# A change to a kernel

A Trainium2 kernel in raw Bass. Each change is traced through the code before it is run; then its result is given, and at the end why.

## The inputs

From the reference program:

~~~python
D_MODEL = 1024
BATCH = 1
SEQ = 512
DEPTH = 2
CHUNK = 64
ROPE_THETA = 10000.0
EPS = 1e-6
NEG = -1e30
N_BRANCH = 3
A_HEADS = 8
A_KV_HEADS = 2
A_HEAD_DIM = 64
A_WINDOW = 128
A_WIN_CHUNKS = A_WINDOW // CHUNK
A_WIDTH = A_HEADS * A_HEAD_DIM
A_KV_WIDTH = A_KV_HEADS * A_HEAD_DIM
B_HEADS = 4
B_KEY_DIM = 64
B_VAL_DIM = 128
B_GATE_RANK = 16
B_GATE_TAU = 16.0
B_KW = B_HEADS * B_KEY_DIM
B_WIDTH = B_HEADS * B_VAL_DIM
C_HEADS = 8
C_Q_RANK = 256
C_KV_RANK = 128
C_NOPE = 64
C_ROPE = 32
C_V = 64
C_WIDTH = C_HEADS * C_V
Q_BLOCK = 128
IN_SIZES = (
    A_WIDTH, A_KV_WIDTH, A_KV_WIDTH, A_WIDTH,
    B_KW, B_KW, B_WIDTH, B_GATE_RANK, B_WIDTH,
    C_Q_RANK, C_KV_RANK, C_ROPE, C_WIDTH,
    N_BRANCH * D_MODEL,
)
IN_WIDTH = sum(IN_SIZES)
kernel_name = "hybrid_swa_gla_mla_gated_merge"
_drawn_inputs = setup_inputs
def setup_inputs(seed: int = 0) -> dict:
    key = jax.random.key(seed)
    ks = jax.random.split(key, 18)
    f32 = jnp.float32
    def nrm(k, shape, scale):
        return jax.random.normal(k, shape, f32) * scale
    return {
        "x": nrm(ks[0], (BATCH, SEQ, D_MODEL), 1.0),
        "norm_g": 1.0 + nrm(ks[1], (DEPTH, D_MODEL), 0.02),
        "w_in": nrm(ks[2], (DEPTH, D_MODEL, IN_WIDTH), D_MODEL ** -0.5),
        "a_sinks": nrm(ks[3], (DEPTH, A_HEADS), 0.5),
        "w_oa": nrm(ks[4], (DEPTH, A_WIDTH, D_MODEL), A_WIDTH ** -0.5),
        "w_alpha": nrm(ks[5], (DEPTH, B_GATE_RANK, B_KW), B_GATE_RANK ** -0.5),
        "b_alpha": nrm(ks[6], (DEPTH, B_KW), 0.1),
        "b_head_g": 1.0 + nrm(ks[7], (DEPTH, B_VAL_DIM), 0.02),
        "w_ob": nrm(ks[8], (DEPTH, B_WIDTH, D_MODEL), B_WIDTH ** -0.5),
        "cq_g": 1.0 + nrm(ks[9], (DEPTH, C_Q_RANK), 0.02),
        "w_uq": nrm(ks[10], (DEPTH, C_Q_RANK, C_HEADS * (C_NOPE + C_ROPE)), C_Q_RANK ** -0.5),
        "ckv_g": 1.0 + nrm(ks[11], (DEPTH, C_KV_RANK), 0.02),
        "w_ukv": nrm(ks[12], (DEPTH, C_KV_RANK, C_HEADS * (C_NOPE + C_V)), C_KV_RANK ** -0.5),
        "w_oc": nrm(ks[13], (DEPTH, C_WIDTH, D_MODEL), C_WIDTH ** -0.5),
        "w_out": nrm(ks[14], (DEPTH, D_MODEL, D_MODEL), D_MODEL ** -0.5),
        "final_g": 1.0 + nrm(ks[15], (D_MODEL,), 0.02),
    }
def setup_inputs(seed=0):
    import zlib
    import numpy as np
    out = dict(_drawn_inputs(seed))
    spreads = {}
    factors = {'norm_g': 2.807,
     'a_sinks': 64.0,
     'b_alpha': 2.679,
     'b_head_g': 6.168,
     'cq_g': 8.0,
     'ckv_g': 8.0,
     'final_g': 8.214}
    for name, (base, spread) in spreads.items():
        noise = np.random.default_rng([zlib.crc32(name.encode()), seed]).standard_normal(out[name].shape)
        drawn = base * np.exp(spread * noise) if base else spread * noise
        out[name] = __import__('jax').numpy.asarray(drawn.astype(out[name].dtype))
    for name, factor in factors.items():
        out[name] = (out[name] * factor).astype(out[name].dtype)
    return out
~~~

## The kernel

This version passes the check below. Parts that the changes do not touch are left out, as marked.

~~~python
from contextlib import ExitStack
import numpy as np
import concourse.bass as bass
from concourse import mybir
F32 = mybir.dt.float32
F32R = mybir.dt.float32r
ALU = mybir.AluOpType
ACT = mybir.ActivationFunctionType
AX_X = mybir.AxisListType.X
DEPTH, D, S, CHUNK, P = 2, 1024, 512, 64, 128
EPS, NEG = 1e-6, -1e30
KT = D // P
TT = S // P
NC = S // CHUNK
A_HEADS, A_KV, A_DH = 8, 2, 64
GROUP = A_HEADS // A_KV
B_HEADS, B_DK, B_DV, B_RANK, B_TAU = 4, 64, 128, 16, 16.0
C_HEADS, C_QR, C_KVR, C_NOPE, C_ROPE, C_V = 8, 256, 128, 64, 32, 64
C_DH = C_NOPE + C_ROPE
A_SCALE, C_SCALE = A_DH ** -0.5, C_DH ** -0.5
BR = 512 // P
PX, PY = 0, 1
PQA = 2
PN1 = 6
PQB = 10
PCQ, PCKV = 12, 14
PN2 = 15
PG = [19, 35, 54]
PM = [23, 39, 58]
PO = [31, 50, 66]
PUKV, PUQ = 47, 48
PW = 70
PIECES = 78
RAW, HL = 3, 3
LATE = 4
WARM = 8
def outputs_of(p):
    if PN1 <= p < PN1 + 4 or PN2 <= p < PN2 + 4:
        return 0
    if any(o <= p < o + 4 for o in PO):
        return 2
    return {PUKV: 8, PUQ: 3, PUQ + 1: 3}.get(p, 1)
def first_output(p):
    return sum(outputs_of(q) for q in range(p))
def signals_before(p):
    return sum(max(outputs_of(q), 1) for q in range(p))
def gate_index(p):
    for b in range(3):
        if PG[b] <= p < PG[b] + 4:
            return b, p - PG[b]
        if PM[b] <= p < PM[b] + 8:
            return b, 4 + p - PM[b]
    return None
def make_schedule():
    todo = [("split_x", 0)]
    def piece(*ps):
        for p in ps:
            for q in range(4):
                todo.append(("quarter", 4 * p + q))
    def step(*names):
        for name, i in names:
            todo.append((name, i))
    piece(PX)
    step(("rms", 0))
    piece(PY)
    step(("rope_k", 0))
    piece(PQA)
    step(("rstd_nat", 0))
    piece(PQA + 1, PQA + 2)
    step(("gla_gate", 0))
    piece(PQA + 3)
    step(("gla_gate", 1))
    piece(PN1, PN1 + 1)
    step(("gla_decay", 0))
    piece(PN1 + 2)
    step(("gla_decay", 1), ("gla_end", 0))
    piece(PN1 + 3, PQB, PQB + 1, PCQ, PCQ + 1, PCKV, PN2)
    step(("latent", 0))
    piece(PN2 + 1)
    step(("latent_norm", 0), ("latent", 1), ("latent_hi", 0))
    piece(PN2 + 2)
    step(("latent_norm", 1), ("latent_lo", 0), ("latent_hi", 1))
    piece(PN2 + 3)
    g, m = PG[0], PM[0]
    piece(g)
    step(("latent_lo", 1), ("tanh", 0), ("gla_state", 0), ("gla_state", 1))
    piece(g + 1)
    step(("tanh", 1), ("silu", 0), ("gla_state", 2), ("gla_state", 3))
    piece(g + 2)
    step(("tanh", 2), ("silu", 1))
    piece(g + 3)
    step(("tanh", 3), ("silu", 2), ("gla_read", 0), ("gla_read", 1), ("gla_read", 2), ("gla_read", 3))
    piece(m)
    step(("silu", 3))
    for h in range(B_HEADS + 1):
        if h < B_HEADS:
            step(("gla_norm", h))
        quarters_of = [("quarter", 4 * (m + 1 + h) + q) for q in range(4)]
        todo.extend(quarters_of[:3])
        if h < B_HEADS:
            step(("gla_out", h))
        step(quarters_of[3])
        if h < B_HEADS:
            step(("gla_hi", h))
        if h >= 1:
            step(("gla_lo", h - 1))
    step(*(("tanh", 4 + j) for j in range(6)))
    piece(m + 6)
    step(("tanh", 10))
    piece(m + 7)
    step(("tanh", 11))
    def quarters(n):
        for _ in range(min(n, len(fill))):
            q = fill.pop(0)
            todo.append(("quarter", q))
            g = gate_index(q // 4)
            if q % 4 == 3 and g is not None:
                b, j = g
                todo.append(("tanh", 12 * b + j))
                if 1 <= j <= BR:
                    todo.append(("silu", BR * b + j - 1))
    fill = [4 * p + q for p in [*range(PO[0], PO[0] + 4), *range(PG[1], PG[1] + 12)] for q in range(4)]
    na = TT * A_KV
    quarters(28)
    for s in range(na + 3):
        y, last = divmod(s - 3, A_KV)
        if s >= 3:
            todo.append(("value_a", s - 3))
        if 2 <= s < na + 2:
            todo.append(("turn", s - 2))
        if s < na:
            todo.append(("score_a", s))
        quarters(1)
        if y >= 1 and last == 0:
            todo.append(("y_lo", y - 1))
        if y >= 0 and last:
            todo.append(("turn_y", y))
        quarters(1)
        if y >= 0 and last:
            todo.append(("y_hi", y))
    quarters(len(fill))
    todo.append(("y_lo", TT - 1))
    piece(PUKV, PUQ, PUQ + 1, *range(PO[1], PO[1] + 4))
    fill = [4 * p + q for p in range(PG[2], PG[2] + 12) for q in range(4)]
    nc_ = TT * C_HEADS
    quarters(10)
    for i in range(nc_ + 3):
        if i >= 3:
            todo.append(("value_c", i - 3))
        if 2 <= i < nc_ + 2:
            todo.append(("turn", na + i - 2))
        if i < nc_:
            todo.append(("score_c", i))
        if i not in (12, 14):
            quarters(1)
        y, h = divmod(i - 3 + 1, C_HEADS)
        if y >= 1 and h < 3:
            todo.append((("turn_y", "y_hi", "y_lo")[h], TT + y - 1))
    quarters(1)
    todo.append(("y_hi", 2 * TT - 1))
    quarters(len(fill))
    todo.append(("y_lo", 2 * TT - 1))
    piece(*range(PO[2], PO[2] + 4), *range(PW, PW + KT))
    return todo
SCHEDULE = make_schedule()
AUX = [s for s in SCHEDULE if s[0] in ("rms", "rstd_nat", "gla_gate", "gla_decay", "gla_end", "latent",
                                       "gla_norm", "turn_y")]
G_X, G_BH, G_CQ, G_CKV, SINKS = 0, 8, 9, 11, 12
PARAMS = 20
ONES, IDENT, LATER, MEMBER = 0, 128, 256, 384
CONSTS = 386
class Signal:
    def __init__(self, ctx, nc, name, per_layer, before=0):
        self.sem = ctx.enter_context(nc.semaphore(name))
        self.per_layer, self.before = per_layer, before
    def at(self, layer, n):
        assert n > 0 or self.before > 0, "a wait on a register's value needs it above zero"
        return layer * self.per_layer + (self.before + max(n, 1 - self.before))
def build_hybrid_trunk(nc, x_t, pieces, params, alpha, tables, consts, final_g, out_t, k_rope_dram, q_rope_dram):
    with ExitStack() as ctx:
        def sb(name, shape, dt=F32):
            return ctx.enter_context(nc.sbuf_tensor(name, shape, dt))
        def sig(name, per_layer, before=0):
            return Signal(ctx, nc, name, per_layer, before)
        xt = sb("xt", [P, KT, S])
        act_hi = sb("act_hi", [P, KT, S], F32R)
        act_lo = sb("act_lo", [P, KT, S], F32R)
        raw = sb("raw", [P, RAW, 1024])
        w_hi = sb("w_hi", [P, HL, 1024], F32R)
        w_lo = sb("w_lo", [P, HL, 1024], F32R)
        gates = sb("gates", [P, 12, S])
        merged = sb("merged", [P, KT, S])
        y_hi = sb("y_hi", [P, BR, S], F32R)
        y_lo = sb("y_lo", [P, BR, S], F32R)
        bank_g = sb("bank_g", [P, 4096])
        bank_a = sb("bank_a", [P, 6144])
        lat_hi = sb("lat_hi", [P, 3, S], F32R)
        lat_lo = sb("lat_lo", [P, 3, S], F32R)
        rope = sb("rope", [P, 4, S])
        rstd = sb("rstd", [P, S])
        work = sb("work", [P, 4, S])
# ... lines 202 to 243 left out
        ring = [ctx.enter_context(nc.psum_tensor(f"ring{i}", [P, S], F32)) for i in range(3)]
        nat = [ctx.enter_context(nc.psum_tensor(f"nat{i}", [P, S], F32)) for i in range(4)]
        aux = ctx.enter_context(nc.psum_tensor("aux", [P, S], F32))
# ... lines 247 to 251 left out
        hi_split, lo_split = sig("hi_split", PIECES), sig("lo_split", PIECES)
        proj_done = sig("proj_done", signals_before(PIECES), HL + 1)
        proj_free = sig("proj_free", first_output(PIECES), KT)
        par_set = sig("par_set", 2)
        x_hi, x_lo = sig("x_hi", KT), sig("x_lo", KT)
        x_sq, x_acc = sig("x_sq", KT, KT - LATE), sig("x_acc", KT, KT - LATE)
        warm_set = sig("warm_set", 0)
        act_used = sig("act_used", 3, 3)
# ... lines 260 to 291 left out
        DVE_TILES = 6
        def attention_of(step):
            if step < TT * A_KV:
                return "a", step // A_KV, step % A_KV, step // A_KV
            c = step - TT * A_KV
            return "c", c // C_HEADS, c % C_HEADS, TT + c // C_HEADS
        LN_EXP = "natural_log_exp_and_others"
        SETUP = 16 * 4
# ... lines 300 to 318 left out
        def _(pool):
            with pool.Fori(0, DEPTH * PIECES // RAW) as group:
                for i in range(RAW):
                    pool.wait_ge(hi_split.sem, group * RAW + (i + 1))
                    nc.gpsimd.tensor_tensor(w_lo[:, i, :], raw[:, i, :], w_hi[:, i, :].bitcast(F32),
                                            ALU.subtract).then_inc(lo_split.sem, 1)
            pool.wait_ge(rstd_set.sem, rstd_set.at(DEPTH, 1))
            for j in range(DVE_TILES, KT):
                pool.wait_ge(gained.sem, j + 1)
                nc.gpsimd.tensor_tensor(gates[:, j, :], gates[:, j, :], rstd[:, :], ALU.mult).then_inc(scaled_pool.sem, 1)
        @block.tensor
        def _(pe):
            def project(layer, quarter):
                p, part = divmod(quarter, 4)
                slot = p % HL
                whi, wlo = w_hi[:, slot, :], w_lo[:, slot, :]
                if part == 0:
# ... lines 336 to 350 left out
                for n in range(lo, hi):
# ... lines 352 to 390 left out
                    if p == PX:
                        pe.wait_ge(x_lo.sem, x_lo.at(layer, k + 1))
                    elif p == PW:
                        pe.wait_ge(merge_lo.sem, merge_lo.at(layer, k + 1))
                    elif p == PUKV and n == 0:
                        pe.wait_ge(lat_lo_set.sem, lat_lo_set.at(layer, 3))
                    elif p in PO and n == 0:
                        pe.wait_ge(y_lo_set.sem, y_lo_set.at(layer, BR * (PO.index(p) + 1)))
                    for i, (stationary, moving) in enumerate(ops):
                        mm = pe.matmul(dst, stationary, moving, start=start and i == 0, stop=stop and i == 2)
                    if done:
                        mm.then_inc(proj_done.sem, 1)
                if p == PIECES - 1 and part < 3:
                    mm.then_inc(act_used.sem, 1)
            def aux_bank(layer, u):
                pe.wait_ge(aux_free.sem, aux_free.at(layer, u))
            pe.wait_ge(warm_set.sem, 1)
            for _ in range(WARM):
                pe.matmul(aux[:, 0:256], o_rstd[:, 0:P], o_rstd[:, 0:256], start=True, stop=True)
            pe.sem_inc(proj_done.sem, proj_done.before)
            pe.sem_inc(act_used.sem, act_used.before)
            with pe.Fori(0, DEPTH) as layer:
                u = 0
                for name, i in SCHEDULE:
                    if name == "quarter":
                        project(layer, i)
                        continue
                    if (name, i) == ("rms", 0):
                        aux_bank(layer, u)
                        pe.wait_ge(setup_loaded.sem, SETUP)
                        pe.wait_ge(x_acc.sem, x_acc.at(layer, LATE))
                        mm = pe.matmul(aux[:, :], ones, sq_sum, start=True, stop=True)
                    elif name == "rstd_nat":
                        aux_bank(layer, u)
                        pe.wait_ge(rstd_set.sem, rstd_set.at(layer, 1))
                        for t in range(TT):
                            mm = pe.transpose(aux[:, t * P:(t + 1) * P], rstd[:, t * P:(t + 1) * P], ident)
                    elif name == "gla_gate":
                        aux_bank(layer, u)
                        pe.wait_ge(proj_free.sem, proj_free.at(layer, first_output(PX) + 1))
                        for t in range(2):
                            ts = slice((2 * i + t) * P, (2 * i + t + 1) * P)
                            mm = pe.matmul(aux[:, t * 256:(t + 1) * 256], ab1[96:96 + B_RANK + 1, ts],
                                           w_alpha[96:96 + B_RANK + 1, :], start=True, stop=True)
                    elif name == "gla_decay":
                        aux_bank(layer, u)
                        for t in range(2):
                            mm = pe.matmul(aux[:, t * 256:(t + 1) * 256], later, log_a[:, 2 * i + t, :],
                                           start=True, stop=True)
                    elif name == "gla_end":
                        aux_bank(layer, u)
                        for j in range(2):
                            for t in range(TT):
                                mm = pe.matmul(aux[:, j * NC + 2 * t:j * NC + 2 * t + 2],
                                               log_a[:, t, j * P:(j + 1) * P], member, start=True, stop=True)
                    elif name == "latent":
                        aux_bank(layer, u)
                        if i == 0:
                            pe.wait_ge(lat_acc.sem, lat_acc.at(layer, 1))
                        else:
                            pe.wait_ge(lat_sq.sem, lat_sq.at(layer, 3))
                        mm = pe.matmul(aux[:, :], ones, sq_sum if i == 0 else sq[0], start=True, stop=True)
                    elif name == "gla_state":
                        ready, n = (nat_free, 8) if i < 2 else (state_set, 4 * (i - 1))
                        value = pe.snap(ready.at(layer, n))
                        pe.lower_val(value)
                        pe.wait_ge(setup_loaded.sem, SETUP)
                        pe.wait_ge(ready.sem, value)
                        bank = nat[i % 2]
                        for c in range(2):
                            rows = slice(CHUNK * c, CHUNK * (c + 1))
                            bank = nat[2 * (i % 2) + c]
                            for h in range(B_HEADS):
                                half = slice(64 * (h % 2), 64 * (h % 2) + 64)
                                col = (h // 2) * P
                                mm = pe.matmul(bank[half, col:col + P], k_dec[rows, i, h * B_DK:(h + 1) * B_DK],
                                               v_b[rows, i, h * B_DV:(h + 1) * B_DV], start=True, stop=True)
                        mm.then_inc(state_in.sem, 1)
                    elif name == "gla_read":
                        if i == 0:
                            pe.wait_ge(state_set.sem, state_set.at(layer, 2 * NC))
                        half = slice(64 * (i % 2), 64 * (i % 2) + 64)
                        for c in range(NC):
                            cs = slice(CHUNK * c, CHUNK * (c + 1))
                            mm = pe.matmul(nat[i][:, cs], state[half, c, i // 2, :], q_b[half, i // 2, cs],
                                           start=True, stop=True)
                        mm.then_inc(read_done.sem, 1)
                    elif name == "gla_norm":
                        aux_bank(layer, u)
                        pe.wait_ge(read_sq.sem, read_sq.at(layer, i + 1))
                        mm = pe.matmul(aux[:, :], ones, o_sq[i % 2], start=True, stop=True)
                    elif name == "score_a":
                        qt, g = divmod(i, A_KV)
                        ready, n = (read_norm, B_HEADS) if i < 2 else (exp_done, i - 1)
                        value = pe.snap(ready.at(layer, n))
                        pe.lower_val(value)
                        pe.wait_ge(setup_loaded.sem, SETUP)
                        pe.wait_ge(ready.sem, value)
                        bank = nat[i % 2]
                        for hh in range(GROUP):
                            h = g * GROUP + hh
                            for c in range(2):
                                q0 = qt * P + c * CHUNK
                                k0, skip = (q0 - CHUNK, 0) if q0 else (0, CHUNK)
                                mm = pe.matmul(bank[c * 64:c * 64 + 64, hh * P + skip:(hh + 1) * P],
                                               q_a[:, h, q0:q0 + CHUNK],
                                               k_a[:, g, k0:q0 + CHUNK], start=True, stop=True)
                        mm.then_inc(scores_done.sem, 1)
                    elif name == "score_c":
                        qt, h = divmod(i, C_HEADS)
                        step, n = TT * A_KV + i, (qt + 1) * P
                        pe.wait_ge(exp_done.sem, exp_done.at(layer, step - 1))
                        if i == 0:
                            pe.wait_ge(proj_free.sem, proj_free.at(layer, first_output(PUQ + 2)))
                            pe.wait_ge(k_rope_placed.sem, k_rope_placed.at(layer, 16))
                            pe.wait_ge(q_rope_placed.sem, q_rope_placed.at(layer, 32))
                        mm = pe.matmul(nat[i % 2][:, 0:n], q_c[0:C_DH, h, qt * P:(qt + 1) * P],
                                       k_c[0:C_DH, h, 0:n], start=True, stop=True)
                        mm.then_inc(scores_done.sem, 1)
                    elif name == "turn":
                        kind, qt, h, _ = attention_of(i)
                        pe.wait_ge(exp_done.sem, exp_done.at(layer, i + 1))
                        if i > 0:
                            pe.wait_ge(turn_out.sem, turn_out.at(layer, i))
                        for b in range(GROUP if kind == "a" else qt + 1):
                            mm = pe.transpose(turn_bank[:, b * P:(b + 1) * P], prob[i % 3][:, b * P:(b + 1) * P], ident)
                        mm.then_inc(turn_done.sem, 1)
                    elif name in ("value_a", "value_c"):
                        step = i if name == "value_a" else TT * A_KV + i
                        kind, qt, h, q_all = attention_of(step)
                        if kind == "a" and step == 0:
                            pe.wait_ge(v_shifted.sem, v_shifted.at(layer, 32))
                        if h == 0 and q_all > 0:
                            pe.wait_ge(y_nat_set.sem, y_nat_set.at(layer, q_all))
                        pe.wait_ge(turn_out.sem, turn_out.at(layer, step + 1))
                        pt = prob_t
                        if kind == "a":
                            for hh in range(GROUP):
                                col = (h * GROUP + hh) * A_DH
                                for c in range(2):
                                    mm = pe.matmul(o_bank[c * 64:c * 64 + 64, col:col + A_DH],
                                                   pt[:, hh * P + c * 64:hh * P + c * 64 + 64],
                                                   (v_as, v_a)[c][:, qt, h * A_DH:(h + 1) * A_DH],
                                                   start=True, stop=True)
                        else:
                            for b in range(qt + 1):
                                mm = pe.matmul(o_bank[:, h * C_V:(h + 1) * C_V], pt[:, b * P:(b + 1) * P],
                                               v_c[:, b, h * C_V:(h + 1) * C_V], start=b == 0, stop=b == qt)
                        mm.then_inc(value_done.sem, 1)
                    elif name == "turn_y":
                        aux_bank(layer, u)
                        pe.wait_ge(y_nat_set.sem, y_nat_set.at(layer, i + 1))
                        for f in range(BR):
                            mm = pe.transpose(aux[:, f * P:(f + 1) * P], y_nat[:, f * P:(f + 1) * P], ident)
                    if (name, i) in AUX:
                        mm.then_inc(aux_ready.sem, 1)
                        u += 1
            pe.wait_ge(x_acc.sem, x_acc.at(DEPTH, LATE))
            pe.wait_ge(aux_free.sem, aux_free.at(DEPTH, 0))
            pe.matmul(aux[:, :], ones, sq_sum, start=True, stop=True).then_inc(aux_ready.sem, 1)
        @block.scalar
        def _(act):
            def split_hi(layer, p):
                i = p % RAW
                act.wait_ge(raw_loaded[i].sem, raw_loaded[i].at(layer, 16 * (p // RAW + 1)))
                act.wait_ge(proj_done.sem, proj_done.at(layer, signals_before(p - HL + 1) if p >= HL else 0))
                nc.scalar.activation(w_hi[:, p % HL, :], raw[:, i, :], ACT.Copy).then_inc(hi_split.sem, 1)
            def rms_of(layer, u, place, dst, n, tmp):
                act.wait_ge(aux_ready.sem, aux_ready.at(layer, u + 1))
                nc.scalar.activation(tmp, aux[:, :], ACT.Ln, scale=1.0 / n, bias=eps[:, 0:1]).then_inc(log_set.sem, 1)
                act.wait_ge(log_set.sem, log_set.at(layer, place + 1))
                nc.scalar.activation(dst, tmp, ACT.Exp, scale=-0.5).then_inc(rough_set.sem, 1)
            def square(layer, n, buffer_used=True):
                if buffer_used:
                    act.wait_ge(x_acc.sem, x_acc.at(layer, n - 2))
                nc.scalar.activation(sq[n % 2], xt[:, (n - 1 - LATE) % KT, :], ACT.Square).then_inc(x_sq.sem, 1)
            act.dma_start(par_all[:, :, :], params).then_inc(par_loaded.sem, 16)
            for j in range(KT // 2):
                act.dma_start(xt[:, 2 * j:2 * j + 2, :], x_t[:, 2 * j:2 * j + 2, :]).then_inc(x_loaded[j].sem, 16)
            act.dma_start(con[:, :], consts).then_inc(setup_loaded.sem, 16)
            act.dma_start(alpha_all[96:96 + B_RANK + 1, :, :], alpha).then_inc(setup_loaded.sem, 16)
            act.dma_start(fin_g[:, :], final_g).then_inc(setup_loaded.sem, 16)
            act.wait_ge(par_loaded.sem, 16)
            for n in range(LATE + 1, KT + 1):
                act.wait_ge(x_loaded[(n - 1 - LATE) // 2].sem, 16)
                square(-1, n, buffer_used=n > LATE + 2)
            with act.Fori(0, DEPTH) as layer:
                u = 0
                for name, i in SCHEDULE:
                    if name == "split_x":
                        nc.scalar.activation(par[:, :], par_all[:, bass.ds(layer, 1), :].rearrange("p a n -> p (a n)"),
                                             ACT.Copy).then_inc(par_set.sem, 1)
                        split_hi(layer, 0)
                        act.wait_ge(par_set.sem, par_set.at(layer, 1))
                        for j in range(KT):
                            act.wait_ge(x_loaded[j // 2].sem, 16)
                            act.wait_ge(proj_free.sem, proj_free.at(layer, j + 1 - KT))
                            if j < 6:
                                act.wait_ge(act_used.sem, act_used.at(layer, j // 2 - 2))
                            nc.scalar.activation(act_hi[:, j, :], xt[:, j, :], ACT.Copy,
                                                 scale=par[:, G_X + j:G_X + j + 1]).then_inc(x_hi.sem, 1)
                            if j == 2:
                                split_hi(layer, 1)
                        for n in range(1, LATE + 1):
                            square(layer, n)
                        split_hi(layer, 2)
                        act.wait_ge(setup_loaded.sem, SETUP)
                        nc.scalar.activation(w_alpha[96:96 + B_RANK + 1, :],
                                             alpha_all[96:96 + B_RANK + 1, bass.ds(layer, 1), :].rearrange(
                                                 "p a n -> p (a n)"), ACT.Copy).then_inc(par_set.sem, 1)
                    elif name == "quarter" and i % 4 == 3:
                        p = i // 4
                        if p + HL < PIECES:
                            split_hi(layer, p + HL)
                        if p in (PCQ, PCQ + 1, PCKV):
                            n = p - PCQ
                            act.wait_ge(proj_free.sem, proj_free.at(layer, first_output(p) + 1))
                            if n == 2:
                                act.wait_ge(lat_acc.sem, lat_acc.at(layer, 1))
                            elif n == 0:
                                act.wait_ge(x_acc.sem, x_acc.at(layer, LATE))
                            nc.scalar.activation(sq[n % 2], latent[:, n, :], ACT.Square).then_inc(lat_sq.sem, 1)
                        if p >= PO[2] and p < PO[2] + 4:
                            for o in range(2):
                                j = 2 * (p - PO[2]) + o
                                act.wait_ge(merged_set.sem, merged_set.at(layer, KT + j + 1))
                                nc.scalar.activation(act_hi[:, j, :], merged[:, j, :], ACT.Copy,
                                                     scale=0.5).then_inc(merge_hi.sem, 1)
                        if PW < p <= PW + KT - LATE:
                            act.wait_ge(proj_free.sem, proj_free.at(layer, first_output(p)))
                            square(layer, LATE + p - PW)
                        if p == PUKV:
                            act.wait_ge(k_rope_saved.sem, k_rope_saved.at(layer, 32))
                            act.wait_ge(read_done.sem, read_done.at(layer, B_HEADS))
                            act.dma_start(k_c[C_NOPE:C_DH, :, :],
                                          k_rope_dram.unsqueeze(1).broadcast_to([C_ROPE, C_HEADS, S])
                                          ).then_inc(k_rope_placed.sem, 16)
                        if p == PUQ:
                            act.wait_ge(rope_out.sem, rope_out.at(layer, 24))
                            for half in range(2):
                                act.dma_start(q_rope_dram[half], work[:, 2 * half, :]).then_inc(q_rope_saved.sem, 16)
                            act.wait_ge(q_rope_saved.sem, q_rope_saved.at(layer, 32))
                            for half in range(2):
                                rows = slice(C_NOPE + 16 * half, C_NOPE + 16 * half + 16)
                                act.dma_start(q_c[rows, :, :], q_rope_dram[half].rearrange("(h r) n -> r h n", h=C_HEADS)
                                              ).then_inc(q_rope_placed.sem, 16)
                        if p == PQA:
                            act.wait_ge(rope_out.sem, rope_out.at(layer, 6))
                            act.dma_start(k_rope_dram[0:16, :], second[64:80, :]).then_inc(k_rope_saved.sem, 16)
                            act.dma_start(k_rope_dram[16:32, :], work[64:80, 0, :]).then_inc(k_rope_saved.sem, 16)
                        if p == PN1 + 3:
                            act.wait_ge(nat_free.sem, nat_free.at(layer, 4))
                            act.wait_ge(v_cleared.sem, v_cleared.at(layer, 1))
                            act.dma_start(v_as[0:64, 1:TT, :], v_a[64:128, 0:TT - 1, :]).then_inc(v_shifted.sem, 16)
                            act.dma_start(v_as[64:128, :, :], v_a[0:64, :, :]).then_inc(v_shifted.sem, 16)
                    elif name == "tanh":
                        b, j = divmod(i, 12)
                        p = PG[b] + j if j < 4 else PM[b] + j - 4
                        act.wait_ge(proj_free.sem, proj_free.at(layer, first_output(p) + 1))
                        nc.scalar.activation(gates[:, j if j >= 4 else 8 + j, :], gates[:, j, :],
                                             ACT.Tanh).then_inc(gate_tanh.sem, 1)
                    elif name == "rms":
                        nc.scalar.preload_act_table_set(LN_EXP)
                        rms_of(layer, u, 0, rstd[:, :], D, ln_ms)
                    elif name == "gla_gate":
                        act.wait_ge(aux_ready.sem, aux_ready.at(layer, u + 1))
                        tile = soft[:, 2 * i:2 * i + 2, :].rearrange("p t n -> p (t n)")
                        nc.scalar.activation(tile, aux[:, :], ACT.Abs).then_inc(gla_soft.sem, 1)
                        act.wait_ge(gla_soft.sem, gla_soft.at(layer, 3 * i + 1))
                        nc.scalar.activation(tile, tile, ACT.Exp, scale=-1.0).then_inc(gla_soft.sem, 1)
                        act.wait_ge(gla_soft.sem, gla_soft.at(layer, 3 * i + 2))
                        nc.scalar.activation(tile, tile, ACT.Ln, bias=1.0).then_inc(gla_soft.sem, 1)
                    elif name == "gla_decay":
                        act.wait_ge(aux_ready.sem, aux_ready.at(layer, u + 1))
                        nc.scalar.activation(dec[:, 2 * i:2 * i + 2, :].rearrange("p t n -> p (t n)"), aux[:, :],
                                             ACT.Exp).then_inc(aux_free.sem, 1)
                    elif name == "gla_end":
                        act.wait_ge(aux_ready.sem, aux_ready.at(layer, u + 1))
                        nc.scalar.activation(decay[:, :], aux[:, 0:2 * NC], ACT.Exp).then_inc(aux_free.sem, 1)
                    elif name == "latent":
                        if i == 1:
                            act.wait_ge(lat_norm.sem, lat_norm.at(layer, 2))
                        rms_of(layer, u, 1 + i, lat_rstd, (C_QR, C_KVR)[i], ln_ms)
                    elif name == "latent_hi":
                        for n in ((0, 1), (2,))[i]:
                            act.wait_ge(lat_norm.sem, lat_norm.at(layer, n + 1))
                            nc.scalar.activation(lat_hi[:, n, :], latent[:, n, :], ACT.Copy).then_inc(lat_hi_set.sem, 1)
                    elif name == "gla_read":
                        act.wait_ge(read_done.sem, read_done.at(layer, i + 1))
                        if i >= 2:
                            continue
                        nc.scalar.activation(o_sq[i % 2], nat[i][:, :], ACT.Square).then_inc(read_sq.sem, 1)
                    elif name == "gla_norm":
                        if i == 0:
                            nc.scalar.preload_act_table_set(LN_EXP)
                        else:
                            act.wait_ge(read_norm.sem, read_norm.at(layer, i))
                        rms_of(layer, u, 3 + i, o_rstd, B_DV, o_ln)
                        if i + 2 < B_HEADS:
                            nc.scalar.activation(o_sq[i % 2], nat[i + 2][:, :], ACT.Square).then_inc(read_sq.sem, 1)
                    elif name == "gla_hi":
                        act.wait_ge(y_pre_set.sem, y_pre_set.at(layer, i + 1))
                        nc.scalar.activation(y_hi[:, i, :], work[:, 2 + i % 2, :], ACT.Copy).then_inc(y_hi_set.sem, 1)
                    elif name in ("score_a", "score_c"):
                        step = i if name == "score_a" else TT * A_KV + i
                        kind, qt, h, q_all = attention_of(step)
                        act.wait_ge(neg_top_set.sem, neg_top_set.at(layer, step + 1))
                        if step >= 3:
                            act.wait_ge(turn_done.sem, turn_done.at(layer, step - 2))
                        if kind == "a":
                            for hh in range(GROUP):
                                nc.scalar.activation(prob[step % 3][:, hh * P:(hh + 1) * P],
                                                     nat[i % 2][:, hh * P:(hh + 1) * P], ACT.Exp, scale=A_SCALE,
                                                     bias=neg_top[:, step % 2, hh:hh + 1],
                                                     accum_out=sums[:, qt, h * GROUP + hh:h * GROUP + hh + 1])
                            nc.scalar.activation(sink_exp[:, qt, h * GROUP:(h + 1) * GROUP], sink_in[:, step % 2, :],
                                                 ACT.Exp).then_inc(exp_done.sem, 1)
                        else:
                            n = (qt + 1) * P
                            nc.scalar.activation(prob[step % 3][:, 0:n], nat[i % 2][:, 0:n], ACT.Exp, scale=C_SCALE,
                                                 bias=neg_top[:, step % 2, 0:1],
                                                 accum_out=sums[:, qt, h:h + 1]).then_inc(exp_done.sem, 1)
                    elif name == "turn":
                        kind, qt, _, _ = attention_of(i)
                        n = (GROUP if kind == "a" else qt + 1) * P
                        act.wait_ge(turn_done.sem, turn_done.at(layer, i + 1))
                        if i >= 1:
                            act.wait_ge(value_done.sem, value_done.at(layer, i))
                        nc.scalar.activation(prob_t[:, 0:n], turn_bank[:, 0:n],
                                             ACT.Copy).then_inc(turn_out.sem, 1)
                    elif name == "y_hi":
                        act.wait_ge(aux_free.sem, aux_free.at(layer, AUX.index(("turn_y", i)) + 1))
                        if i % TT == 0:
                            act.wait_ge(proj_done.sem, proj_done.at(layer, signals_before(PO[i // TT] + 4)))
                        ts = slice((i % TT) * P, (i % TT + 1) * P)
                        nc.scalar.activation(y_hi[:, :, ts], y_pre[:, :].rearrange("p (f n) -> p f n", f=BR),
                                             ACT.Copy).then_inc(y_hi_set.sem, 1)
                    if (name, i) in AUX:
                        u += 1
            nc.scalar.preload_act_table_set(LN_EXP)
            for j in range(KT):
                act.wait_ge(proj_free.sem, proj_free.at(DEPTH, j + 1 - KT))
                if j >= KT - LATE:
                    square(DEPTH, j - (KT - LATE) + 1)
                nc.scalar.activation(gates[:, j, :], xt[:, j, :], ACT.Copy,
                                     scale=fin_g[:, j:j + 1]).then_inc(gained.sem, 1)
            rms_of(DEPTH, 0, 0, rstd[:, :], D, ln_ms)
            for j in range(DVE_TILES, KT):
                act.wait_ge(scaled_pool.sem, j - DVE_TILES + 1)
                act.dma_start(out_t[:, j, :], gates[:, j, :]).then_inc(out_sent[1].sem, 16)
        @block.vector
        def _(dve):
            def add_square(layer, n):
                dve.wait_ge(x_sq.sem, x_sq.at(layer, n))
                if n == LATE + 1:
                    nc.vector.tensor_copy(sq_sum, sq[n % 2]).then_inc(x_acc.sem, 1)
                else:
                    dve.wait_ge(x_acc.sem, x_acc.at(layer, n - 1))
                    nc.vector.tensor_tensor(sq_sum, sq_sum, sq[n % 2], ALU.add).then_inc(x_acc.sem, 1)
            def refine(layer, u, place, y, n):
                dve.wait_ge(rough_set.sem, rough_set.at(layer, place + 1))
                nc.vector.tensor_tensor(y_nat[:, :], y, y, ALU.mult).then_inc(newton.sem, 1)
                dve.wait_ge(newton.sem, newton.at(layer, 2 * place + 1))
                nc.vector.scalar_tensor_tensor(y_nat[:, :], aux[:, :], n * EPS, y_nat[:, :], ALU.add,
                                               ALU.mult).then_inc(aux_free.sem, 1)
                dve.wait_ge(aux_free.sem, aux_free.at(layer, u + 1))
                nc.vector.tensor_scalar(y_nat[:, :], y_nat[:, :], -0.5 / n, 1.5, ALU.mult,
                                        ALU.add).then_inc(newton.sem, 1)
                dve.wait_ge(newton.sem, newton.at(layer, 2 * place + 2))
                return nc.vector.tensor_tensor(y, y_nat[:, :], y, ALU.mult)
            def rotary_products(layer, before, first, second_half, cos, sin, rows, last_reader=None):
                if before:
                    dve.wait_ge(rope_out.sem, rope_out.at(layer, before))
                ops = [(0, first, cos), (1, second_half, sin), (2, second_half, cos), (3, first, sin)]
                for n, (slot, half, table) in enumerate(ops):
                    last = nc.vector.tensor_tensor(work[rows, slot, :], half, table, ALU.mult)
                    last.then_inc(rope_prod.sem, 1)
            def evacuated(layer, p, n=1):
                dve.wait_ge(proj_done.sem, proj_done.at(layer, signals_before(p) + n))
            nc.vector.memset(o_rstd, 0.0).then_inc(warm_set.sem, 1)
            nc.vector.memset(eps[:, :], EPS).then_inc(eps_set.sem, 1)
            for free in (proj_free, aux_free, y_nat_set):
                dve.sem_inc(free.sem, free.before)
            for n in range(LATE + 1, KT + 1):
                add_square(-1, n)
            with dve.Fori(0, DEPTH) as layer:
                u = 0
                for name, i in SCHEDULE:
                    if name == "split_x":
                        for j in range(KT):
                            dve.wait_ge(x_hi.sem, x_hi.at(layer, j + 1))
                            nc.vector.scalar_tensor_tensor(act_lo[:, j, :], xt[:, j, :], par[:, G_X + j:G_X + j + 1],
                                                           act_hi[:, j, :].bitcast(F32), ALU.mult,
                                                           ALU.subtract).then_inc(x_lo.sem, 1)
                        for n in range(1, LATE + 1):
                            add_square(layer, n)
                        nc.vector.tensor_scalar(neg_sink[:, :], par[:, SINKS:SINKS + A_HEADS], -1.0, None,
# ... lines 788 to 945 left out
                    elif name == "quarter" and i % 4 == 3:
# ... lines 947 to 1052 left out
                        elif p >= PW:
                            evacuated(layer, p)
                            nc.vector.tensor_tensor(xt[:, p - PW, :], xt[:, p - PW, :], res,
                                                    ALU.add).then_inc(proj_free.sem, 1)
                            if PW < p <= PW + KT - LATE:
                                add_square(layer, LATE + p - PW)
                    if (name, i) in AUX:
                        u += 1
            for n in range(1, LATE + 1):
                add_square(DEPTH, n)
            refine(DEPTH, 0, 0, rstd[:, :], D).then_inc(rstd_set.sem, 1)
# ... lines 1064 to 1071 left out
    def put(layer, p, w, cols, tiles=None):
        w = w[:, cols].reshape(-1, P, len(cols))
        w = w if tiles is None else w[tiles]
        out[layer, p, :, :w.shape[0] * w.shape[2]] = w.transpose(1, 0, 2).reshape(P, -1)
# ... lines 1076 to 1116 left out
def rotary_tables():
    out = np.zeros((P, 4, S), np.float32)
    pos = np.arange(S, dtype=np.float32)
    for n, dim in enumerate((A_DH, C_ROPE)):
        inv = (10000.0 ** (-np.arange(0, dim, 2) / dim)).astype(np.float32)
        ang = (inv[:, None] * pos[None, :]).astype(np.float32)
        reps = P // len(inv)
        out[:, 2 * n] = np.tile(np.cos(ang), (reps, 1))
        out[:, 2 * n + 1] = np.tile(np.sin(ang), (reps, 1))
    return out
def constant_table():
    t = np.arange(P)
    same = t[:, None] // CHUNK == t[None, :] // CHUNK
    out = np.zeros((P, CONSTS), np.float32)
    out[:, ONES:ONES + P] = 1.0
    out[:, IDENT:IDENT + P] = np.eye(P)
    out[:, LATER:LATER + P] = (same & (t[:, None] > t[None, :])) / B_TAU
    out[:, MEMBER:MEMBER + 2] = (t[:, None] // CHUNK == np.arange(2)[None, :]) / B_TAU
    return out
def kernel(x, norm_g, w_in, a_sinks, w_oa, w_alpha, b_alpha, b_head_g, w_ob, cq_g, w_uq, ckv_g, w_ukv, w_oc, w_out,
# ... lines 1137 to 1159 left out
    aps = [nc.dram_tensor(name, a.shape, mybir.dt.from_np(a.dtype), kind="ExternalInput").ap()
           for name, a in arrays.items()]
    out_t = nc.dram_tensor("out_t", (P, KT, S), F32, kind="ExternalOutput").ap()
    k_rope_dram = nc.dram_tensor("k_rope_dram", (C_ROPE, S), F32, kind="Internal").ap()
    q_rope_dram = nc.dram_tensor("q_rope_dram", (2, P, S), F32, kind="Internal").ap()
# ... lines 1165 to 1169 left out
~~~

## The check

Each version is built for the chip and then run in the instruction-level simulator with its race detector on. The run must end, and the outputs must be finite and agree with the reference within bounds. A version can fail by a data race, a semaphore race, a deadlock, NaN or inf, wrong values, a read of memory that it has not written, or a refusal by the build. The simulator fills memory that was never written with NaN and refuses most reads of bytes that still belong to an earlier tile.

## Change 1, to the kernel above

~~~diff
--- before.py
+++ after.py
@@ -32,8 +32,8 @@
 PW = 70
 PIECES = 78
 RAW, HL = 3, 3
-LATE = 4
-WARM = 8
+LATE = 2
+WARM = 14
 def outputs_of(p):
     if PN1 <= p < PN1 + 4 or PN2 <= p < PN2 + 4:
         return 0
@@ -553,7 +553,7 @@
             def split_hi(layer, p):
                 i = p % RAW
                 act.wait_ge(raw_loaded[i].sem, raw_loaded[i].at(layer, 16 * (p // RAW + 1)))
-                act.wait_ge(proj_done.sem, proj_done.at(layer, signals_before(p - HL + 1) if p >= HL else 0))
+                act.wait_ge(proj_done.sem, proj_done.at(layer, signals_before(p - HL + 1) if p >= HL else p - HL + 1))
                 nc.scalar.activation(w_hi[:, p % HL, :], raw[:, i, :], ACT.Copy).then_inc(hi_split.sem, 1)
             def rms_of(layer, u, place, dst, n, tmp):
                 act.wait_ge(aux_ready.sem, aux_ready.at(layer, u + 1))
~~~

### Trace

1. Hunks. `LATE = 4` becomes 2: it touches `x_sq` and `x_acc` (`before` = KT - LATE), the loops over `sq`, `sq_sum` and `xt`, and the tail's `j >= KT - LATE`. `WARM = 8` becomes 14: matmuls on `aux` reading `o_rstd`. In `split_hi`, the `proj_done` wait for p < HL goes from n = 0 to n = p - HL + 1, that is -2, -1, 0, guarding `w_hi` and whatever followed that wait on the scalar queue.

2. LATE, start. `before` = 6. The prologue runs n = 3..8, squaring `xt[:, (n - 1 - LATE) % KT, :]` = tiles 0..5. `buffer_used=n > LATE + 2` starts at n = 5 with `x_acc.at(-1, 3)` = -8+6+3 = 1, the copy made at n = 3 from `sq[1]`. That is the correct slot. At n = 8 the wait is 4, after n = 6 was added. Both counters end at 6.

3. LATE, in a layer. n = 1, 2 square tiles 6, 7; at layer 0 their waits are 5 and 6, and the sums reach 8. `rms` waits `x_acc.at(0, 2)` = 8. At the layer's end p = 71..76 squares n = 3..8, tiles 0..5, after `proj_free.at(layer, first_output(p))`, which means tile p-71 has its residual. DVE adds the same n after its own residual for p, so no cycle forms. At n = 3 the copy replaces `sq_sum`; its readers are long evacuated through `aux_ready`. The tail's j = 6, 7 squares n = 1, 2. The counts close.

4. Latent squares share `sq`. n = 0 waits `x_acc.at(layer, LATE)`, now 2, so both early squares are added before either slot is reused. Closed by that line.

5. WARM. The fourteen matmuls all follow `pe.wait_ge(warm_set.sem, 1)`, each starts and stops, and the Trainium skill states that matmuls complete in program order, so `rms` overwrites `aux` after them. Only time is added.

6. `split_hi` values. `proj_done.before` = 4. Layer 0: waits 2, 3, 4, all met by `pe.sem_inc(proj_done.sem, proj_done.before)`. Layer 1, with N = `signals_before(PIECES)`: waits N+2, N+3, N+4. Pieces 75, 76, 77 are the last users of slots 0, 1, 2, and the last eight pieces have one signal each, so piece 75 ends at N+2, 76 at N+3, 77 at N+4. Each slot of `w_hi` is freed by exactly its last reader. `w_lo` follows through `hi_split`. For the weights the wait is sufficient.

7. What else did the old n = 0 wait order? `split_hi(layer, 0)` precedes the j loop writing `act_hi`. Formerly it held ACT until piece 77 was complete. Now it only waits for piece 75. At j = 2 `split_hi(layer, 1)` waits for piece 76; `split_hi(layer, 2)`, which waits for 77, comes after the loop.

8. Who still reads `act_hi`? The PW pieces, including 77, consume the merged tiles placed there. The part-to-tile lines of `project` are left out, but `act_used` is incremented after parts 0, 1, 2 of piece 77 and waited as `j // 2 - 2`, so tiles 0,1 go with part 0, 2,3 with part 1, 4,5 with part 2. Tiles 6,7 belong to part 3, which has no `act_used` signal.

9. Layer 1 by hand. j = 0: `act_used` 3+1, part 0 done. j = 4, 5: `act_used` 3+3, part 2 done. j = 6: `if j < 6` skips it, leaving `proj_free.at(1, -1)`, the residual of piece 76. Does that imply piece 77's part 3 finished? No: DVE's `evacuated(layer, 76)` only needs piece 76's signal. j = 7 uses `proj_free.at(1, 0)`, which follows `evacuated` for 77, so tile 7 is covered.

10. Could earlier ACT work cover j = 6? The last such wait in layer 0 is at p = 76, for piece 75's residual; quarter 77 has no applicable wait. `x_loaded` is a constant from setup. `par_set` is ACT's own. So the copy to `act_hi[:, 6, :]` and the PE read of that tile by piece 77 have no edge. DVE's `act_lo[:, 6, :]` write is safe, since DVE waited for piece 77 before entering layer 1. The engines are unsynchronized except by semaphores, so only a wait could have supplied the order.

11. Weighing: LATE, WARM and the weight slots close. The remaining fault is the write-after-read on `act_hi` tile 6 at the start of layer 1, between ACT and PE, left open once the wait on piece 77 moved past the loop. No wait is unreachable, so a hang is not expected; a wrong value would be a consequence met later. The forecast is a data race, with residual doubt over the omitted tile order in `project`.

Verdict before the run: it fails with a data race (chance of passing: 14 in 100).

### Result

The version failed with a data race.

~~~text
RaceCondition: Single-core race (core 0)
WRITE(act_hi) without proper synchronization with prior op READ(act_hi) which is PE instruction #2346, but this WRITE is only synchronized with PE instructions through #2343.
Prior Instruction I-3440 :  PE Matmult out=[dt.float32@ring2_set:[[512, 128], [1, 512]]] in=[dt.float32r@act_hi_set+3072:[[4096, 128], [1, 512]], dt.float32r@w_lo_set+2816:[[3072, 128], [1, 128]]] start_tensor_calc=False stop_tensor_calc=False tile_size=(128, 128) tile_position=(0, 0) 
Current Instruction I-3559 : ACT Activation wait:S[proj_free]>=R[Activation_tmp_3556] out=[dt.float32r@act_hi_set+3072:[[4096, 128], [1, 512]]] in=[dt.float32@xt_set+3072:[[4096, 128], [1, 512]], 0, dt.float32@par_set+6:[[20, 128], [1, 1]], 0] func=ActivationFunctionType.Copy  update:S[x_hi]++1
~~~

## Trying a fix

Steps 9 and 10 found this fault: +3072 is tile 6 of `act_hi`; PE #2346 is the read, ACT is synchronized only through #2343. The copy at j = 6 needs the completion of piece 77. An `else` branch on `if j < 6` supplies it and keeps the slot-wise `split_hi` waits.

~~~diff
--- before.py
+++ after.py
@@ -588,4 +588,6 @@
                             if j < 6:
                                 act.wait_ge(act_used.sem, act_used.at(layer, j // 2 - 2))
+                            else:
+                                act.wait_ge(proj_done.sem, proj_done.at(layer, 0))
                             nc.scalar.activation(act_hi[:, j, :], xt[:, j, :], ACT.Copy,
                                                  scale=par[:, G_X + j:G_X + j + 1]).then_inc(x_hi.sem, 1)
~~~

In layer 1 `proj_done.at(layer, 0)` is N+4, the signal of piece 77, so tiles 6 and 7 are written after its last matmul. In layer 0 it is 4, met by PE's initial increment. The old wait at `split_hi(layer, 0)` had the same value earlier on ACT, so no cycle is added. What remains is the unseen placement of `sq` and `sq_sum`, where `LATE = 2` could expose a second race. Chance of passing: 88 in 100.

The patched version passed the check.

The run confirms that the race on tile 6 is gone and that no second fault shows; the patched version was not run on a chip. The patch cures the fault. It gives up only a copy of tile 6 while piece 77 still streams tile 7; at j = 7 the wait repeats an order that `proj_free` already gives. Moving `split_hi(layer, 2)` ahead of the copy at j = 6 would put its wait on piece 77 before that copy too; that version was not run. The feared trouble with `sq` and `sq_sum` did not appear.

## Why change 1 failed

The deciding rule comes from the message and from the Trainium skill's overview page: engines run in parallel and are ordered only through semaphores, so a write must wait for the other engine's last read. Before the change, the n = 0 wait in `split_hi(layer, 0)` on piece 77 stood ahead of every `act_hi` copy and protected them all.

A chip could overwrite tile 6 while piece 77 still streams it, giving wrong sums; this was not run.

The trace in hindsight. Steps 7 to 10 decided it and hold: the moved wait, then j = 6 left with the residual of piece 76. Step 8 inferred the order of tiles by part from `j // 2 - 2`, since those lines of `project` are left out; the message, which names a read of tile 6 as the one that ACT had not waited for, settles that doubt. The patched version passed, which also bears out steps 2 to 6 on `LATE`, `WARM` and the weight slots as far as this check reaches.

To carry over. When a wait that stood ahead of a loop is loosened for one buffer, list every later write on that queue that it also ordered, and check that some wait still orders each index, above all the indices that a guard such as `if j < 6` skips.
